# A change to a kernel

A Trainium2 kernel in raw Bass. Each change is traced through the code before it is run; then its result is given, and at the end why.

## The inputs

From the reference program:

~~~python
D_MODEL = 1024
BATCH = 1
SEQ = 512
DEPTH = 2
D_CONV = D_MODEL
CONV_WIDTH = 3
RET_HEADS = 4
RET_QK_DIM = 128
RET_V_DIM = 256
RET_QK = RET_HEADS * RET_QK_DIM
RET_V = RET_HEADS * RET_V_DIM
CHUNK = 128
ROPE_BASE = 10000.0
D_FF = 4 * D_MODEL
EPS = 1e-6
MAX_START = 1024
IN_SIZES = (D_CONV, D_CONV, D_CONV, RET_QK, RET_QK, RET_V, RET_V, D_MODEL, D_MODEL)
D_IN = 3 * D_CONV + 2 * RET_QK + 2 * RET_V + 2 * D_MODEL
DEPTH_2 = 1
GRID_W = 64
CTX_LEN = 256
N_MIXERS = 2
N_MOD = 6
NORM_EPS = 1e-6
NA_HEADS = 16
NA_HEAD_DIM = D_MODEL // NA_HEADS
NA_WIN_H = 8
NA_WIN_W = 16
HY_FILTER_WIDTH = 64
HY_EMB_DIM = 33
HY_BANDS = (HY_EMB_DIM - 1) // 2
HY_SHORT_WIDTH = 3
HY_DECAY_TARGET = 1e-2
HY_SHORT_DECAY_PCT = 0.3
HY_LONG_DECAY_PCT = 1.5
D_FF_2 = 2816
FFN_CONV_WIDTH = 3
_drawn_inputs = setup_inputs
def setup_inputs(seed=0):
    out = dict(first_inputs(seed))
    for name, value in second_inputs(seed + 1).items():
        if name != "x":
            out[name + "_2"] = value
    return out
def setup_inputs(seed=0):
    import zlib
    import numpy as np
    out = dict(_drawn_inputs(seed))
    spreads = {}
    factors = {'ret_norm': 6.576,
     'norm_final': 2.727,
     'l0_norm1_2': 7.842,
     'l0_na_q_gain_2': 8.0,
     'l0_na_k_gain_2': 8.0,
     'l0_na_rpb_2': 8.0,
     'l0_ffn_conv_b_2': 31.567,
     'l0_norm2_2': 8.0}
    for name, (base, spread) in spreads.items():
        noise = np.random.default_rng([zlib.crc32(name.encode()), seed]).standard_normal(out[name].shape)
        drawn = base * np.exp(spread * noise) if base else spread * noise
        out[name] = __import__('jax').numpy.asarray(drawn.astype(out[name].dtype))
    for name, factor in factors.items():
        out[name] = (out[name] * factor).astype(out[name].dtype)
    return out
~~~

## The kernel

This version passes the check below. Parts that the changes do not touch are left out, as marked.

~~~python
from contextlib import ExitStack
import numpy as np
import concourse.bass as bass
from concourse import mybir
F32 = mybir.dt.float32
F32R = mybir.dt.float32r
I32 = mybir.dt.int32
ACT = mybir.ActivationFunctionType
ALU = mybir.AluOpType
AX_X = mybir.AxisListType.X
P = 128
D = 1024
DT = D // P
S = 512
DEPTH = 2
EPS = 1e-6
RING = 4
BLK = DT * P
RH, RQK, RV = 4, 128, 256
TOK = S // P
ROPE_BASE = 10000.0
FF = 4 * D
FF_GROUPS = FF // D
V_WIDE = 512
V_TILES = D // V_WIDE
QK_JOBS = 2 * RH
V_JOBS = RH * RV // P
G_JOBS = RH * RV // P
PAIR_JOBS = 2 * DT
CONV_JOBS = 3 * DT
O_JOBS = DT
JOB_V = 0
JOB_QK = JOB_V + V_JOBS
JOB_G = JOB_QK + QK_JOBS
JOB_RET = JOB_G + G_JOBS
JOB_CONV = JOB_RET + PAIR_JOBS
JOB_MIX = JOB_CONV + CONV_JOBS
JOB_O = JOB_MIX + PAIR_JOBS
JOB_FF = JOB_O + O_JOBS
FF_GROUP_JOBS = 2 * DT
LAYER_JOBS = JOB_FF + FF_GROUPS * FF_GROUP_JOBS
TILE_H = 0
TILE_V = TILE_H + DT
TILE_QK = TILE_V + V_JOBS
TILE_OG = TILE_QK + QK_JOBS
TILE_BZ = TILE_OG + DT
TILE_MIX = TILE_BZ + DT
TILE_H2 = TILE_MIX + DT
TILE_FF = TILE_H2 + DT
LAYER_TILES = TILE_FF + FF_GROUPS * DT
EV_G = 0
EV_RET = EV_G + G_JOBS
EV_CONV = EV_RET + DT
EV_MIX = EV_CONV + DT
EV_FF = EV_MIX + DT
EV_LAYER = EV_FF + FF_GROUPS * DT
MOD_TILES = 6 * DT
MOD_LAYER = MOD_TILES // DEPTH
MOD_GROUP = MOD_LAYER // FF_GROUPS
MOD_CTX = 2 * DT * MOD_GROUP // MOD_TILES
MOD_REST = MOD_GROUP - MOD_CTX
MOD_GROUPS = MOD_TILES // MOD_GROUP
MOD_ORDER = [t for g in range(MOD_GROUPS) for t in
             [g * MOD_CTX + s for s in range(MOD_CTX)] + [2 * DT + g * MOD_REST + s for s in range(MOD_REST)]]
CTX = 256
GRID_W, GRID_H = 64, S // 64
NH, HD = 16, 64
WIN = 16
CT = CTX // P
QUARTERS = 4
QT_TILES = DT // QUARTERS
QT_HEADS = NH // QUARTERS
KEYS = 256
KEY0 = [0, 64, 192, 256]
KIND = [0, 1, 1, 2]
REAL = [slice(0, 192), slice(0, KEYS), slice(64, KEYS)]
REAL_KEYS = [s.stop - s.start for s in REAL]
MASKS = sum(REAL_KEYS)
MASK_OFF = [0, REAL_KEYS[0], REAL_KEYS[0] + REAL_KEYS[1]]
UNIT_KEYS = KEYS + CTX
BIAS_LEN = 3 * UNIT_KEYS
REACH_COLS = 32
REACH = REACH_COLS * GRID_H
TOEPLITZ_OFF = [REACH - 192, 0, 0]
V_STARTS = [0, 64, 192, 320, 384]
VA, VB, VC, VD, VE, VX0, VX1 = range(7)
V_COLS = QT_TILES * P
CHUNK_COLS = [[KEYS, KEYS + P, 64, 0], [KEYS, KEYS + P, 0, 128], [KEYS, KEYS + P, 128, 0], [KEYS, KEYS + P, 64, 128]]
SHARED_V = [VB, VD]
OWN_V = [[(VA, slice(0, 64)), (VC, slice(0, P))], [(VC, slice(0, P)), (VE, slice(64, P))]]
QT_JOBS = 3 * QT_TILES
QT_UNITS = QT_HEADS * TOK
ITEMS = 3 * QT_TILES
MASKED = 1e30
BIG = 3e38
# ... lines 96 to 98 left out
ATT_JOB = DEPTH * LAYER_JOBS
ATT_ROUND = ATT_JOB // RING
WO_ROUND = ATT_ROUND + QUARTERS * QT_JOBS // RING
FF2_ROUND = WO_ROUND + DT // RING
ATT_TILE = DEPTH * LAYER_TILES
ATT_EV = DEPTH * EV_LAYER
# ... lines 105 to 107 left out
PAR_RET = PAR_NORM2 + DT
PAR_CONV = PAR_RET + DT
PAR_LAYER = PAR_CONV + 3 * DT
PAR_FINAL = DEPTH * PAR_LAYER
PAR_N1 = PAR_FINAL + DT
PAR_N2 = PAR_N1 + DT
PAR_QG = PAR_N2 + DT
PAR_KG = PAR_QG + 1
PAR_CONV2 = PAR_KG + 1
PAR_CB2 = PAR_CONV2 + 3 * FF2_T
PAR_BMOD = PAR_CB2 + FF2_T
PAR_BCTX = PAR_BMOD + 2 * MOD_TILES
PAR_FREQ = PAR_BCTX + 4 * DT
PAR_COND = PAR_FREQ + 1
PARAMS = -(-(PAR_COND + 2 * DT) // 8) * 8
HALF_PI = float(np.pi / 2)
PI_LOW = 3.1415925
INV_2PI = float(1.0 / (2.0 * np.pi))
TWO_PI_1 = 6.28125
TWO_PI_2 = 1.9350051879882812e-03
TWO_PI_3 = float(2 * np.pi - 6.28125 - 1.9350051879882812e-03)
ROUND_MAGIC = 12582912.0
def build(nc, x, ctx_in, weights, mod_weights, params, positions, decay, key_mask, rpb, block_ones, ident, out):
    ROUNDS = weights.shape[0] // RING
    X_PARTS, X_PART = DT // 2, 2
    LATE = 3
    ctx = ExitStack()
    with ctx:
        sem = lambda name: ctx.enter_context(nc.semaphore(name))
        KB = 1024
        base = -(-nc.sbuf_base // 64) * 64
        def at(name, offset, shape, dt=F32):
            return nc.alloc_sbuf_tensor_at(name, [P, *shape], dt, offset=base + offset)
        def pair(name, offset):
            return (at(name + "_hi", offset, [DT, S], F32R), at(name + "_lo", offset + 16 * KB, [DT, S], F32R),
                    at(name + "_hi_f", offset, [DT, S]), at(name + "_lo_f", offset + 16 * KB, [DT, S]))
        X = at("X", 0, [DT, S])
        H_hi, H_lo, Hf, Hlf = pair("H", 16 * KB)
        A_hi, A_lo, Af, Alf = pair("A", 48 * KB)
        B_hi, B_lo, Bf, Blf = pair("B", 80 * KB)
        C_hi, C_lo, Cf, Clf = pair("C", 112 * KB)
# ... lines 149 to 152 left out
        rope = at("rope", 200 * KB, [2, S])
        par = at("par", 204 * KB, [PARAMS])
        ones = at("ones", 204 * KB + 4 * PARAMS, [P])
        mod = at("mod", 204 * KB + 4 * PARAMS + 512, [2 * MOD_TILES])
        cond = at("cond", 204 * KB + 4 * PARAMS + 512 + 8 * MOD_TILES, [DT, 2])
# ... lines 158 to 160 left out
        E = at("E", 104 * KB, [4, S])
        ROOT, SUMSQ = 2, 3
        ctx_acc = at("ctx_acc", 106 * KB, [MOD_CTX, P])
        mod_w = at("mod_w", 80 * KB, [MOD_GROUP, BLK])
        ST = at("ST", 112 * KB, [3, 2, S], F32R)
# ... lines 166 to 168 left out
        z_pos = at("z_pos", 124 * KB, [S], I32)
# ... lines 170 to 198 left out
        MIN, SUM, INV, IDLE = 0, 3, 6, 9
        SCORE_BANKS, TURN_BANKS = (4, 5, 0), (6, 7, 1)
        ps = ctx.enter_context(nc.psum_tensor("ps", [P, 8, 512], F32))
        NORM_BANK, MOD_BANK = 4, 5
        RET_BANKS, VAR_BANK = (4, 5, 1), 0
        O_BANKS = (6, 2)
# ... lines 205 to 211 left out
        ss_ready = sem("ss_ready")
# ... lines 213 to 223 left out
        x_squared = sem("x_squared")
# ... lines 225 to 228 left out
        par_loaded = sem("par_loaded")
        decay_loaded = sem("decay_loaded")
        angles_ready = sem("angles_ready")
        sines_ready = sem("sines_ready")
        cond_sig = sem("cond_sig")
        mod_loaded = sem("mod_loaded")
        mod_summed = sem("mod_summed")
# ... lines 236 to 264 left out
        by_group = mod[:, :].rearrange("p (g s w) -> p g s w", s=MOD_GROUP, w=2)
        def vector(which, m=0, who=0):
            if who:
                return mod_ctx[:, (which * DT + m) * 2:(which * DT + m) * 2 + 1]
            at_tile = MOD_ORDER.index(which * DT + m)
            return mod[:, at_tile * 2:at_tile * 2 + 1]
        def all_of(which, who=0):
            if who:
                return mod_ctx[:, 2 * which * DT:2 * (which + 1) * DT].rearrange(
                    "p (g s w) -> p g s w", s=MOD_CTX, w=2)[:, :, :, 0]
            if which < 2:
                g = which * DT // MOD_CTX
                return by_group[:, g:g + DT // MOD_CTX, 0:MOD_CTX, 0]
            g = (which - 2) * DT // MOD_REST
            return by_group[:, g:g + DT // MOD_REST, MOD_CTX:, 0]
        block = ctx.enter_context(nc.Block())
        @block.sync
        def _(sp):
# ... lines 283 to 285 left out
            for q in range(RING):
                sp.dma_start(w_raw[:, q, :], weights[q]).then_inc(w_loaded[q], 16)
            def load_rounds(first, last):
                with sp.Fori(first, last) as i:
                    for q in range(RING):
                        sp.wait_ge(w_lo_ready, i * RING + (q - RING + 1))
                        sp.dma_start(w_raw[:, q, :], weights[i * RING + q]).then_inc(w_loaded[q], 16)
# ... lines 293 to 301 left out
        def _(pool):
            def low(n, q):
                pool.wait_ge(w_hi_ready, n + 1)
                nc.gpsimd.tensor_tensor(w_lo[:, q, :], w_raw[:, q, :], w_hi[:, q, :].bitcast(F32),
                                        ALU.subtract).then_inc(w_lo_ready, 1)
            def low_rounds(first, last):
                with pool.Fori(first, last) as i:
                    for q in range(RING):
                        low(i * RING + q, q)
            low_rounds(0, ATT_ROUND)
            with pool.Fori(0, QUARTERS // 2) as b:
                for half in range(2):
# ... lines 314 to 316 left out
                    for hh in range(QT_HEADS):
# ... lines 318 to 321 left out
                        for kind in range(3):
# ... lines 323 to 325 left out
                            last = nc.gpsimd.tensor_tensor(
                                bias[:, side, o:o + n], mask_sb[:, MASK_OFF[kind]:MASK_OFF[kind] + n],
                                toeplitz[:, side, t:t + n], ALU.subtract)
                        last.then_inc(bias_ready, 1)
            low_rounds(WO_ROUND, ROUNDS)
        @block.tensor
        def _(pe):
            def product(dst, w, xs, start, stop):
                for a, (l, r) in enumerate(((0, 0), (0, 1), (1, 0))):
                    mm = nc.tensor.matmul(dst, w[l], xs[r], start=start and a == 0, stop=stop and a == 2)
                return mm
            def job(n, q, hi, lo, tiles, kt=DT):
                pe.wait_ge(w_lo_ready, n + 1)
                pe.wait_ge(bank_free, n + 1)
                for k in range(kt):
                    if tiles is not None:
                        pe.wait_ge(tiles_ready, tiles + (k + 1))
                    mm = product(ps[:, q, :], (w_hi[:, q, k * P:(k + 1) * P], w_lo[:, q, k * P:(k + 1) * P]),
                                 (hi[:, k, :], lo[:, k, :]), k == 0, k == kt - 1)
                mm.then_inc(jobs_done, 1)
            def jobs(n0, count, hi, lo, tiles, kt=DT, before=None):
                with pe.Fori(0, count // RING) as i:
                    for q in range(RING):
                        if before is not None and q == 0:
                            pe.wait_ge(*before)
                        job(n0 + i * RING + q, q, hi, lo, tiles, kt)
            def norm_sum(v):
                pe.wait_ge(ss_ready, v + 1)
                nc.tensor.matmul(ps[:, NORM_BANK, :], ones[:, :], E[:, SUMSQ, :], start=True,
                                 stop=True).then_inc(ms_ready, 1)
            def value_jobs(n0, tiles):
                pe.wait_ge(bank_free, n0 + RING)
# ... lines 358 to 369 left out
            def attention(L):
                pe.wait_ge(tiles_ready, L * LAYER_TILES + TILE_OG)
                def scores(u):
                    h, j = divmod(u, TOK)
                    if u >= 3:
                        pe.wait_ge(st_ready, L * 16 + (u - 2))
                    k_tile = slice(j * P, (j + 1) * P)
                    product(ps[:, RET_BANKS[u % 3], 0:S - j * P], (A_hi[:, RH + h, k_tile], A_lo[:, RH + h, k_tile]),
                            (A_hi[:, h, j * P:S], A_lo[:, h, j * P:S]), True, True).then_inc(sc_ready, 1)
                def values(u):
                    h, j = divmod(u, TOK)
                    pe.wait_ge(st_ready, L * 16 + (u + 1))
                    if j == 0 and h >= 2:
                        pe.wait_ge(o_copied, L * RH + (h - 1))
                    n = S - j * P
                    for t in range(2):
                        v = slice((2 * h + t) * P, (2 * h + t + 1) * P)
                        mm = product(ps[:, O_BANKS[h % 2] + t, j * P:S], (V_hi[:, j, v], V_lo[:, j, v]),
                                     (ST[:, u % 3, 0, 0:n], ST[:, u % 3, 1, 0:n]), j == 0, j == TOK - 1)
                    mm.then_inc(pv_done, 1)
                def variance(h):
                    pe.wait_ge(o_copied, L * RH + (h + 1))
                    if h:
                        pe.wait_ge(dev_ready, L * RH + h)
                    nc.tensor.matmul(ps[:, VAR_BANK, :], ones[:, :], Alf[:, h, :], start=True, stop=False)
                    nc.tensor.matmul(ps[:, VAR_BANK, :], ones[:, :], Alf[:, RH + h, :], start=False,
                                     stop=True).then_inc(var_ready, 1)
                units = RH * TOK
                scores(0)
                scores(1)
                for u in range(units):
                    if u + 2 < units:
                        scores(u + 2)
                    values(u)
                    if u % TOK == 1 and u > TOK:
                        variance(u // TOK - 1)
                variance(RH - 1)
            pe.sem_inc(jobs_done, RING)
            pe.sem_inc(bank_free, RING)
            pe.sem_inc(mod_used, 1)
            with pe.Fori(0, DEPTH) as L:
                n = L * LAYER_JOBS
                tiles = L * LAYER_TILES
                norm_sum(2 * L)
                value_jobs(n + JOB_V, tiles + TILE_H)
                jobs(n + JOB_QK, QK_JOBS, H_hi, H_lo, tiles + TILE_H)
                attention(L)
                jobs(n + JOB_G, G_JOBS, H_hi, H_lo, tiles + TILE_H, before=(dev_ready, L * RH + RH))
                with pe.Fori(0, PAIR_JOBS // RING) as i:
                    for q in range(RING):
# ... lines 420 to 432 left out
                with pe.Fori(0, FF_GROUPS // 2) as g2:
                    for half, (hi, lo) in enumerate(((A_hi, A_lo), (C_hi, C_lo))):
# ... lines 435 to 437 left out
                        jobs(ng + DT, DT, hi, lo, tiles + TILE_FF + g2 * (2 * DT) + half * DT)
                        pe.wait_ge(mod_summed, L * FF_GROUPS + g + 1)
                        for s in range(MOD_GROUP):
                            nc.tensor.matmul(ps[:, MOD_BANK, bass.ds((g * MOD_GROUP + s) * 2, 2)], mod_w[:, s, 0:P],
# ... lines 442 to 449 left out
            nc.tensor.matmul(ps[:, MOD_BANK, 0:CTX], ones[:, :], ctx_sum[:, :], start=True,
                             stop=True).then_inc(ctx_ms_ready, 1)
            pe.wait_ge(late_loaded, 16 * LATE)
            def quarter(b, half):
                n0 = b * (2 * QT_JOBS) + (ATT_JOB + half * QT_JOBS)
                item0 = b * (2 * ITEMS) + half * ITEMS
                def slot(s):
                    return (half * QT_JOBS + s) % RING
                def head_sums(i):
                    width = CTX if i in (2, 4) else S
                    pe.wait_ge(sq_ready, item0 + (i + 1))
                    if i >= 2:
                        pe.wait_ge(hn_root, item0 + (i - 1))
                    nc.tensor.matmul(ps[:, 4 + i % 2, 0:width], block_sb[:, :], prob[:, i % 2, 0:width],
                                     start=True, stop=True).then_inc(hn_ready, 1)
                def ctx_product(s, t, col):
                    q = slot(s)
                    pe.wait_ge(w_lo_ready, n0 + (s + 1))
                    for k in range(DT):
                        pe.wait_ge(hc_ready, k + 1)
                        mm = product(ps[:, 6 + t, col:col + CTX],
                                     (w_hi[:, q, k * P:(k + 1) * P], w_lo[:, q, k * P:(k + 1) * P]),
                                     (HC_hi[:, k, :], HC_lo[:, k, :]), k == 0, k == DT - 1)
                    return mm
                def ctx_keys(s, t):
                    ctx_product(s, t, 0).then_inc(kc_mm, 1)
                def turn_values():
                    pe.wait_ge(vt_ready, (b * 2 + half) * QT_TILES + QT_TILES)
                    for tile in range(7):
                        for t in range(QT_TILES):
                            if tile < len(V_STARTS):
                                src = vt[:, t, V_STARTS[tile]:V_STARTS[tile] + P]
                            else:
                                src = vt_ctx[:, t, (tile - 5) * P:(tile - 4) * P]
                            c = (tile % 2) * V_COLS + t * P
                            mm = nc.tensor.transpose(ps[:, 4 + tile // 2, c:c + P], src, ident_sb[:, :])
                        if tile % 2 or tile == 6:
                            mm.then_inc(v_mm, 1)
# ... lines 488 to 511 left out
                def scores(u):
                    hh, i = divmod(u, TOK)
                    t, rows = hh // 2, slice(HD * (hh % 2), HD * (hh % 2) + HD)
                    qs = (q_hi[rows, t, i * P:(i + 1) * P], q_lo[rows, t, i * P:(i + 1) * P])
                    step = S - KEY0[i]
                    first = t * (S + CTX) + KEY0[i]
                    ks = [x[rows, first:first + 2 * step].rearrange("p (a n) -> p a n", n=step)[:, :, 0:KEYS]
                          for x in (k_hi, k_lo)]
                    product(ps[:, SCORE_BANKS[u % 3], :], qs, ks, True, True).then_inc(s_ready, 1)
                def turn(u):
                    pe.wait_ge(prob_ready, unit0 + (u + 1))
                    for c, at_col in enumerate(CHUNK_COLS[u % TOK]):
                        mm = nc.tensor.transpose(ps[:, TURN_BANKS[u % 3], c * P:(c + 1) * P],
                                                 prob[:, u % 3, at_col:at_col + P], ident_sb[:, :])
                    mm.then_inc(turned, 1)
# ... lines 527 to 568 left out
        def _(act):
            act.dma_start(par[:, :], params).then_inc(par_loaded, 16)
            act.dma_start(z_pos[:, :], positions).then_inc(par_loaded, 16)
            def ahead(r, q):
                s = (q + RING - 1) % RING
                m = r if q == 0 else r + 1
                if isinstance(m, int) and m >= ROUNDS:
                    return
                act.wait_ge(w_loaded[s], (m + 1) * 16)
                act.wait_ge(jobs_done, m * RING + (s + 1))
                nc.scalar.activation(w_hi[:, s, :], w_raw[:, s, :], ACT.Copy).then_inc(w_hi_ready, 1)
            def phase(r0, rounds, epilogue=None, per_body=1):
                with act.Fori(0, rounds // per_body) as i:
                    for s in range(per_body * RING):
                        r, q = r0 + i * per_body + s // RING, s % RING
                        ahead(r, q)
                        if epilogue is not None:
                            epilogue(r, i, s)
            def evacuate(r, q, func, dst):
                act.wait_ge(jobs_done, r * RING + (q + 1 + RING))
                nc.scalar.activation(dst, ps[:, q, :], func).then_inc(ev_ready, 1)
            def gates(dst):
                def epilogue(r, i, s):
                    if s % 2 == 0:
                        evacuate(r, s, ACT.Sigmoid, dst[:, s, :])
                return epilogue
            def root(v):
                act.wait_ge(ms_ready, v + 1)
                nc.scalar.activation(E[:, ROOT, :], ps[:, NORM_BANK, :], ACT.Sqrt, bias=eps[:, :],
                                     scale=1.0 / D).then_inc(rt_ready, 1)
            def first_high(q):
                act.wait_ge(w_loaded[q], 16)
                nc.scalar.activation(w_hi[:, q, :], w_raw[:, q, :], ACT.Copy).then_inc(w_hi_ready, 1)
            def high_parts(v, shift=None):
                for m in range(DT):
                    act.wait_ge(h_scaled, v * DT + (m + 1))
                    if shift is None:
                        high = nc.scalar.activation(H_hi[:, m, :], Hlf[:, m, :], ACT.Copy)
                    else:
                        high = nc.scalar.activation(H_hi[:, m, :], Hlf[:, m, :], ACT.Identity, bias=vector(shift, m))
                    high.then_inc(h_high, 1)
            act.wait_ge(par_loaded, 32)
            nc.scalar.activation(cond[:, :, :], par[:, PAR_COND:PAR_COND + 2 * DT], ACT.Sigmoid).then_inc(cond_sig, 1)
            for j in range(X_PARTS):
                part = slice(j * X_PART, (j + 1) * X_PART)
                act.wait_ge(x_loaded[j], 16)
                nc.scalar.activation(Hf[:, part, :], X[:, part, :], ACT.Square).then_inc(x_squared, 1)
            act.dma_start(decay_sb[:, :, :], decay).then_inc(decay_loaded, 16)
            act.wait_ge(angles_ready, 1)
            nc.scalar.activation(rope[:, 0, :], Cf[:, 4, :], ACT.Sin).then_inc(sines_ready, 1)
            nc.scalar.activation(rope[:, 1, :], Cf[:, 5, :], ACT.Sin).then_inc(sines_ready, 1)
            first_high(0)
            root(0)
            for q in range(1, RING - 1):
                first_high(q)
            with act.Fori(0, DEPTH) as L:
                r = L * (LAYER_JOBS // RING)
                high_parts(2 * L)
                phase(r + JOB_V // RING, (V_JOBS + QK_JOBS) // RING)
                for h in range(RH):
                    act.wait_ge(pv_done, L * (RH * TOK) + TOK * (h + 1))
                    for t in range(2):
                        nc.scalar.activation(Clf[:, 2 * h + t, :], ps[:, O_BANKS[h % 2] + t, :], ACT.Copy)
                        sq = nc.scalar.activation(Alf[:, h + RH * t, :], ps[:, O_BANKS[h % 2] + t, :], ACT.Square)
                    sq.then_inc(o_copied, 1)
                    act.wait_ge(var_ready, L * RH + (h + 1))
                    nc.scalar.activation(Af[:, h, :], ps[:, VAR_BANK, :], ACT.Sqrt, bias=eps[:, :],
                                         scale=1.0 / RV).then_inc(dev_ready, 1)
# ... lines 637 to 639 left out
                def conv_in(r, i, s):
                    if s % 3 == 0:
                        evacuate(r, s % RING, ACT.Copy, Cf[:, s % RING, :])
# ... lines 643 to 647 left out
                with act.Fori(0, FF_GROUPS) as g:
                    rg = r + JOB_FF // RING + g * (FF_GROUP_JOBS // RING)
                    act.wait_ge(mod_used, L * FF_GROUPS + g + 1)
                    act.dma_start(mod_w[:, :, :], mod_weights[L * FF_GROUPS + g]).then_inc(mod_loaded, 16)
                    phase(rg, DT // RING, lambda r, i, s: evacuate(r, s, ACT.Relu, E[:, s, :]))
                    phase(rg + DT // RING, DT // RING)
# ... lines 654 to 656 left out
            act.wait_ge(jobs_done, ATT_JOB + RING)
            act.wait_ge(mod_used, DEPTH * FF_GROUPS + 1)
            act.dma_start(mask_sb[:, :], key_mask).then_inc(late_loaded, 16)
            act.dma_start(block_sb[:, :], block_ones).then_inc(late_loaded, 16)
# ... lines 661 to 663 left out
            for m in range(DT):
                act.wait_ge(xn_ready, m + 1)
                nc.scalar.activation(Hf[:, m, :], X[:, m, :], ACT.Square).then_inc(xn_squared, 1)
            root(2 * DEPTH + 1)
            act.wait_ge(ctx_ms_ready, 1)
# ... lines 669 to 679 left out
                def place(s):
                    n = half * QT_JOBS + s
                    return r0 + n // RING, n % RING
# ... lines 683 to 695 left out
                def head_roots(i):
                    width = CTX if i in (2, 4) else S
                    act.wait_ge(hn_ready, item0 + (i + 1))
                    if i >= 2:
                        act.wait_ge(item_ready, item0 + (i - 1))
                    nc.scalar.activation(head_root[:, i % 2, 0:width], ps[:, 4 + i % 2, 0:width], ACT.Sqrt,
                                         bias=eps[:, :], scale=1.0 / HD).then_inc(hn_root, 1)
                def exponentials(u):
                    s = u % 3
                    act.wait_ge(min_ready, unit0 + (u + 1 + 2 * TOK))
                    nc.scalar.activation(prob[:, s, :], prob[:, s, :], ACT.Exp,
                                         bias=stat[:, MIN + s:MIN + s + 1], scale=-1.0,
                                         accum_out=stat[:, SUM + s:SUM + s + 1]).then_inc(exp_ready, 1)
                def copy_turned(u):
                    act.wait_ge(turned, unit0 + (u + 1))
                    nc.scalar.activation(pt[:, (u // 2) % 2, :, u % 2, :],
                                         ps[:, TURN_BANKS[u % 3], :].rearrange("p (c n) -> p c n", n=P),
                                         ACT.Copy).then_inc(pt_ready, 1)
# ... lines 714 to 748 left out
            for g, kt in enumerate(FF2_GROUPS):
                def gate(r, i, s):
                    if s % 2:
                        return
                    t = s // 2
                    act.wait_ge(jobs_done, r * RING + (s + 1 + RING))
                    nc.scalar.activation(gated[:, t, 1:S + 1], ps[:, s, :], ACT.Copy).then_inc(ev_ready, 1)
                    m = i * 2 + (m0 + t)
                    act.wait_ge(conv_ready, m + 1)
                    nc.scalar.activation(conv[:, t, :], conv[:, t, :], ACT.Gelu,
                                         bias=par[:, bass.ds(m + PAR_CB2, 1)]).then_inc(ev_ready, 1)
                phase(r, 2 * kt // RING, gate)
                if g < len(FF2_GROUPS) - 1:
# ... lines 762 to 770 left out
        def _(dve):
            fence = dve.drain
            V = nc.vector
            def split(whole, hi, lo, ready=tiles_ready):
                fence()
                V.tensor_copy(hi, whole)
                fence()
                V.tensor_tensor(lo, whole, hi.bitcast(F32), ALU.subtract).then_inc(ready, 1)
            def column(base, L, m=0):
                return par[:, bass.ds(L * PAR_LAYER + m + base, 1)]
            def job_done(r, q):
                dve.wait_ge(jobs_done, r * RING + (q + 1 + RING))
            def sum_squares(m, first):
                fence()
                V.tensor_tensor(E[:, 0, :], X[:, m, :], X[:, m, :], ALU.mult)
                fence()
                if first:
                    return V.tensor_copy(E[:, SUMSQ, :], E[:, 0, :])
                return V.tensor_tensor(E[:, SUMSQ, :], E[:, SUMSQ, :], E[:, 0, :], ALU.add)
            def norm(v, gain):
                dve.wait_ge(rt_ready, v + 1)
                V.reciprocal(E[:, ROOT, :], E[:, ROOT, :])
                fence()
                def scaled(m):
                    V.scalar_tensor_tensor(out=Hlf[:, m, :], in0=X[:, m, :], scalar=gain(m),
                                           in1=E[:, ROOT, :], op0=ALU.mult, op1=ALU.mult).then_inc(h_scaled, 1)
                def low(m):
                    dve.wait_ge(h_high, v * DT + (m + 1))
                    V.tensor_tensor(H_lo[:, m, :], Hlf[:, m, :], H_hi[:, m, :].bitcast(F32),
                                    ALU.subtract).then_inc(tiles_ready, 1)
                scaled(0)
                for m in range(DT):
                    if m + 1 < DT:
                        scaled(m + 1)
                    low(m)
            def add_to_stream(r, i, q, squares=False, first=False):
                job_done(r, q)
                m = i * RING + q
                add = V.tensor_tensor(X[:, m, :], X[:, m, :], ps[:, q, :], ALU.add)
                add.then_inc(bank_free, 1)
                if squares:
                    return sum_squares(m, first)
            V.memset(ones[:, :], 1.0)
            V.memset(eps[:, :], EPS)
            def add_square(m):
                fence()
                if m == 0:
                    return V.tensor_copy(E[:, SUMSQ, :], Hf[:, 0, :])
                return V.tensor_tensor(E[:, SUMSQ, :], E[:, SUMSQ, :], Hf[:, m, :], ALU.add)
            dve.wait_ge(par_loaded, 32)
            V.tensor_copy(Cf[:, 0, :], z_pos[:, :])
            fence()
            V.tensor_scalar(Cf[:, 0, :], Cf[:, 0, :], par[:, PAR_FREQ:PAR_FREQ + 1], None, ALU.mult)
            for which, shift in ((0, 0.25), (1, 0.0)):
                fence()
                V.tensor_scalar(Cf[:, 1, :], Cf[:, 0, :], INV_2PI, shift, ALU.mult, ALU.add)
                fence()
                V.tensor_scalar(Cf[:, 1, :], Cf[:, 1, :], ROUND_MAGIC, None, ALU.add)
                fence()
                V.tensor_scalar(Cf[:, 1, :], Cf[:, 1, :], -ROUND_MAGIC, None, ALU.add)
                fence()
                V.scalar_tensor_tensor(out=Cf[:, 2, :], in0=Cf[:, 1, :], scalar=-TWO_PI_1, in1=Cf[:, 0, :],
                                       op0=ALU.mult, op1=ALU.add)
                fence()
                V.scalar_tensor_tensor(out=Cf[:, 3, :], in0=Cf[:, 1, :], scalar=-TWO_PI_2, in1=Cf[:, 2, :],
                                       op0=ALU.mult, op1=ALU.add)
                fence()
                V.scalar_tensor_tensor(out=Cf[:, 2, :], in0=Cf[:, 1, :], scalar=-TWO_PI_3, in1=Cf[:, 3, :],
                                       op0=ALU.mult, op1=ALU.add)
                fence()
                if which == 0:
                    V.tensor_scalar(Cf[:, 2, :], Cf[:, 2, :], HALF_PI, None, ALU.add)
                    fence()
                V.tensor_scalar(Cf[:, 4 + which, :], Cf[:, 2, :], PI_LOW, -PI_LOW, ALU.min, ALU.max)
            fence()
            V.tensor_scalar(Cf[P // 2:P, 5, :], Cf[P // 2:P, 5, :], -1.0, None, ALU.mult).then_inc(angles_ready, 1)
            dve.wait_ge(cond_sig, 1)
            V.tensor_tensor(cond[:, :, :].rearrange("p k c -> p (k c)"), cond[:, :, :].rearrange("p k c -> p (k c)"),
                            par[:, PAR_COND:PAR_COND + 2 * DT], ALU.mult)
            for m in range(DT):
                if m % X_PART == 0:
                    dve.wait_ge(x_squared, m // X_PART + 1)
                last = add_square(m)
            last.then_inc(ss_ready, 1)
            with dve.Fori(0, DEPTH) as L:
                r = L * (LAYER_JOBS // RING)
                norm(2 * L, lambda m: column(PAR_NORM1 + m, L))
                for i in range(V_JOBS // RING):
                    job_done(r + (JOB_V // RING + i), RING - 1)
                    for t in range(TOK):
                        bank = ps[:, i * TOK + t, :].rearrange("p (h v) -> p h v", v=RV)
                        V.tensor_reduce(small[:, 0:2], bank, AX_X, ALU.add)
                        fence()
                        V.tensor_scalar(small[:, 2:4], small[:, 0:2], -1.0 / RV, None, ALU.mult)
                        fence()
                        for h in range(2):
                            last = V.tensor_scalar(Cf[:, 0, h * RV:(h + 1) * RV], bank[:, h, :],
                                                   small[:, 2 + h:3 + h], None, ALU.add)
                        if i == 0:
                            last.then_inc(bank_free, 2)
                        cols = slice(i * 512, (i + 1) * 512)
                        split(Cf[:, 0, :], V_hi[:, t, cols], V_lo[:, t, cols])
                fence()
                dve.wait_ge(sines_ready, 2)
                dve.wait_ge(decay_loaded, 16)
                with dve.Fori(0, QK_JOBS // RING) as i:
# ... lines 877 to 949 left out
                for i in range(O_JOBS // RING):
                    for q in range(RING):
                        last = add_to_stream(r + (JOB_O // RING + i), i, q, True, i == 0 and q == 0)
                last.then_inc(ss_ready, 1)
                norm(2 * L + 1, lambda m: column(PAR_NORM2 + m, L))
                def ff_up(n_ev, hi, lo, lo_f):
                    with dve.Fori(0, DT // RING) as i:
                        for q in range(RING):
                            m = i * RING + q
                            dve.wait_ge(ev_ready, n_ev + i * RING + (q + 1))
                            V.tensor_tensor(lo_f[:, m, :], E[:, q, :], ps[:, q, :], ALU.mult).then_inc(bank_free, 1)
                            split(lo_f[:, m, :], hi[:, m, :], lo[:, m, :])
                def ff_down(rg, last_group):
                    if not last_group:
                        with dve.Fori(0, DT // RING) as i:
                            for q in range(RING):
                                add_to_stream(rg + i, i, q)
                        return
                    for i in range(DT // RING):
                        for q in range(RING):
                            last = add_to_stream(rg + i, i, q, True, i == 0 and q == 0)
                    last.then_inc(ss_ready, 1)
                def mod_sums(g):
                    dve.wait_ge(mod_loaded, (L * FF_GROUPS + g + 1) * 16)
                    for who, tiles, acc in ((1, MOD_CTX, ctx_acc[:, :, :]), (0, MOD_GROUP, mod_w[:, :, 0:P])):
                        V.tensor_scalar(acc, mod_w[:, 0:tiles, 0:P], cond[:, 0, who:who + 1], None, ALU.mult)
                        for k in range(1, DT):
                            fence()
                            last = V.scalar_tensor_tensor(out=acc, in0=mod_w[:, 0:tiles, k * P:(k + 1) * P],
                                                          scalar=cond[:, k, who:who + 1], in1=acc,
                                                          op0=ALU.mult, op1=ALU.add)
                    last.then_inc(mod_summed, 1)
                for g in range(FF_GROUPS):
                    rg = r + (JOB_FF + g * FF_GROUP_JOBS) // RING
                    ff_up(L * EV_LAYER + (EV_FF + g * DT),
                          *((A_hi, A_lo, Alf) if g % 2 == 0 else (C_hi, C_lo, Clf)))
                    mod_sums(g)
                    ff_down(rg + DT // RING, g == FF_GROUPS - 1)
                dve.wait_ge(mod_used, L * FF_GROUPS + (FF_GROUPS + 1))
                lanes = L * (2 * MOD_LAYER)
                V.tensor_tensor(mod[:, bass.ds(lanes, 2 * MOD_LAYER)], ps[:, MOD_BANK, 0:2 * MOD_LAYER],
                                par[:, bass.ds(lanes + PAR_BMOD, 2 * MOD_LAYER)], ALU.add)
                lanes = L * (2 * DT)
                V.tensor_tensor(mod_ctx[:, bass.ds(lanes, 2 * DT)], ps[:, MOD_BANK, 2 * MOD_LAYER:2 * MOD_LAYER + 2 * DT],
                                par[:, bass.ds(lanes + PAR_BCTX, 2 * DT)], ALU.add)
            def by_column(ap):
                return ap.rearrange("p (r c) -> p c r", c=GRID_W)
            def in_columns(ap):
                return ap.rearrange("p (c r) -> p c r", r=GRID_H)
# ... lines 999 to 1005 left out
            V.tensor_scalar(gains[:, 3 * DT:3 * DT + 1], par[:, PAR_QG:PAR_QG + 1], -HD ** -0.5, None, ALU.mult)
            dve.wait_ge(rt_ready, 2 * DEPTH + 1)
            V.reciprocal(E[:, ROOT, :], E[:, ROOT, :])
            fence()
            for m in range(DT + 1):
# ... lines 1011 to 1014 left out
                if m:
                    dve.wait_ge(xn_squared, m)
                    last = add_square(m - 1)
            last.then_inc(ss_ready, 1)
            dve.wait_ge(ctx_squared, 1)
            V.tensor_reduce(ctx_sum[:, :], ctx_sq[:, :, :].rearrange("p k t -> p t k"), AX_X,
                            ALU.add).then_inc(ctx_ss_ready, 1)
            def adaptive(v, gain0, shift, columns_order):
                dve.wait_ge(rt_ready, v + 1)
                V.reciprocal(E[:, ROOT, :], E[:, ROOT, :])
                fence()
                def scaled(m):
                    src, rstd, dst = X[:, m, :], E[:, ROOT, :], Hlf[:, m, :]
                    if columns_order:
                        src, rstd, dst = by_column(src), by_column(rstd), in_columns(dst)
                    V.scalar_tensor_tensor(out=dst, in0=src, scalar=gains[:, gain0 + m:gain0 + m + 1], in1=rstd,
                                           op0=ALU.mult, op1=ALU.mult).then_inc(h_scaled, 1)
                def low(m):
                    dve.wait_ge(h_high, (v - 1) * DT + (m + 1))
                    V.scalar_tensor_tensor(out=H_lo[:, m, :], in0=Hlf[:, m, :], scalar=vector(shift, m),
                                           in1=H_hi[:, m, :].bitcast(F32), op0=ALU.add,
                                           op1=ALU.subtract).then_inc(tiles_ready, 1)
# ... lines 1037 to 1061 left out
            def quarter(b, half):
# ... lines 1063 to 1066 left out
                def item(i):
# ... lines 1068 to 1078 left out
                    mul = V.scalar_tensor_tensor(out=whole, in0=src, scalar=q_gain if s < 2 else k_gain,
                                                 in1=head_root[:, i % 2, 0:width], op0=ALU.mult, op1=ALU.mult)
                    mul.then_inc(kc_read if is_ctx else bank_free, 1)
                    split(whole, hi, lo, item_ready)
                def least(u):
                    hh, i = divmod(u, TOK)
                    s, o = u % 3, KIND[i] * UNIT_KEYS
                    if i == 0:
                        dve.wait_ge(bias_ready, (b * 2 + half) * QT_HEADS + (hh + 1))
                    dve.wait_ge(s_ready, unit0 + (u + 1))
                    V.memset(stat[:, IDLE + s:IDLE + s + 1], 0.0)
                    V.tensor_tensor_reduce(prob[:, s, :], ps[:, SCORE_BANKS[s], :], bias[:, hh % 2, o:o + UNIT_KEYS],
                                           1.0, BIG, ALU.add, ALU.min, stat[:, MIN + s:MIN + s + 1]).then_inc(min_ready, 1)
                def divide(u):
                    s = u % 3
                    dve.wait_ge(exp_ready, unit0 + (u + 1))
                    V.reciprocal(stat[:, INV + s:INV + s + 1], stat[:, SUM + s:SUM + s + 1])
                    fence()
                    V.tensor_scalar(prob[:, s, :], prob[:, s, :], stat[:, INV + s:INV + s + 1], None,
                                    ALU.mult).then_inc(prob_ready, 1)
                def output(hh):
                    rows = slice(HD * (hh % 2), HD * (hh % 2) + HD)
                    m = (b * 2 + half) * QT_TILES + hh // 2
                    dve.wait_ge(o_ready, (b * 2 + half) * QT_HEADS + (hh + 1))
                    V.tensor_copy(A_hi[rows, m, :], ps[rows, 2 + hh % 2, :])
                    fence()
                    V.tensor_tensor(A_lo[rows, m, :], ps[rows, 2 + hh % 2, :], A_hi[rows, m, :].bitcast(F32),
                                    ALU.subtract).then_inc(o_split, 1)
# ... lines 1107 to 1174 left out
def tiles_of(w):
    k, m = w.shape
    return w.reshape(k // P, P, m // P, P).transpose(2, 1, 0, 3).reshape(m // P, P, k)
def columns(v):
    return np.ascontiguousarray(v.reshape(-1, P).T)
# ... lines 1180 to 1194 left out
def decay_table():
    log_gamma = np.log1p(-np.exp2(-5.0 - np.arange(RH)))
    rel = np.arange(S)[None, :] - np.arange(P)[:, None]
    t = np.where(rel >= 0, np.exp(log_gamma[:, None, None] * np.maximum(rel, 0)), 0.0) * RQK ** -0.5
    return np.ascontiguousarray(t.transpose(1, 0, 2).astype(np.float32))
def stream_of_features(x):
    return np.ascontiguousarray(x.T.reshape(-1, P, x.shape[0]).transpose(1, 0, 2))
# ... lines 1202 to 1217 left out
def key_masks():
    masks = []
    for tile, kind in ((0, 0), (1, 1), (3, 2)):
        qc = tile * (P // GRID_H) + np.arange(P) // GRID_H
        kc = (KEY0[tile] + np.arange(KEYS)) // GRID_H
        first = np.clip(qc - WIN // 2, 0, GRID_W - WIN)[:, None]
        masks.append(np.where((kc >= first) & (kc < first + WIN), 0.0, MASKED)[:, REAL[kind]])
    return np.concatenate(masks, 1).astype(np.float32)
def toeplitz_biases(rpb):
    reach_left = WIN // 2
    cq, rq = np.arange(P) // GRID_H, np.arange(P) % GRID_H
    cl, rk = np.arange(REACH) // GRID_H - reach_left, np.arange(REACH) % GRID_H
    wide = np.pad(rpb, ((0, 2), (0, 0), (P // GRID_H, P // GRID_H + REACH_COLS)))
    dr = rk[None, :] - rq[:, None] + GRID_H - 1
    dc = cl[None, :] - cq[:, None] + WIN - 1 + P // GRID_H
    return np.ascontiguousarray(wide[:, dr, dc])
def parameters(a):
# ... lines 1235 to 1238 left out
    cond = np.stack([columns(a["c_2"][0]), columns(a["c_ctx_2"])], 2).reshape(P, -1)
    parts = layers + [
        columns(a["norm_final"]), columns(a["l0_norm1_2"]), columns(a["l0_norm2_2"]),
        np.tile(a["l0_na_q_gain_2"], 2)[:, None], np.tile(a["l0_na_k_gain_2"], 2)[:, None],
        columns(a["l0_ffn_conv_w_2"].reshape(-1)), columns(a["l0_ffn_conv_b_2"]),
        np.repeat(columns(a["l0_b_mod_2"])[:, MOD_ORDER], 2, axis=1),
        np.repeat(columns(a["l0_b_mod_2"])[:, :2 * DT], 2, axis=1), np.tile(freq, 2)[:, None], cond]
    p = np.concatenate(parts, 1)
    return np.pad(p, ((0, 0), (0, PARAMS - p.shape[1])))
def kernel(**inputs):
# ... lines 1249 to 1270 left out
    args = [nc.dram_tensor(name, v.shape, mybir.dt.from_np(v.dtype), kind="ExternalInput").ap()
            for name, v in arrays.items()]
    out = nc.dram_tensor("out", (P, DT, S), F32, kind="ExternalOutput").ap()
# ... lines 1274 to 1277 left out
~~~

## The check

Each version is built for the chip and then run in the instruction-level simulator with its race detector on. The run must end, and the outputs must be finite and agree with the reference within bounds. A version can fail by a data race, a semaphore race, a deadlock, NaN or inf, wrong values, a read of memory that it has not written, or a refusal by the build. The simulator fills memory that was never written with NaN and refuses most reads of bytes that still belong to an earlier tile.

## Change 1, to the kernel above

~~~diff
--- before.py
+++ after.py
@@ -407,7 +407,7 @@
             pe.sem_inc(jobs_done, RING)
             pe.sem_inc(bank_free, RING)
             pe.sem_inc(mod_used, 1)
-            with pe.Fori(0, DEPTH) as L:
+            for L in range(DEPTH):
                 n = L * LAYER_JOBS
                 tiles = L * LAYER_TILES
                 norm_sum(2 * L)
@@ -614,17 +614,19 @@
                 act.wait_ge(x_loaded[j], 16)
                 nc.scalar.activation(Hf[:, part, :], X[:, part, :], ACT.Square).then_inc(x_squared, 1)
             act.dma_start(decay_sb[:, :, :], decay).then_inc(decay_loaded, 16)
-            act.wait_ge(angles_ready, 1)
-            nc.scalar.activation(rope[:, 0, :], Cf[:, 4, :], ACT.Sin).then_inc(sines_ready, 1)
-            nc.scalar.activation(rope[:, 1, :], Cf[:, 5, :], ACT.Sin).then_inc(sines_ready, 1)
             first_high(0)
             root(0)
             for q in range(1, RING - 1):
                 first_high(q)
-            with act.Fori(0, DEPTH) as L:
+            for L in range(DEPTH):
                 r = L * (LAYER_JOBS // RING)
                 high_parts(2 * L)
-                phase(r + JOB_V // RING, (V_JOBS + QK_JOBS) // RING)
+                phase(r + JOB_V // RING, 1)
+                if L == 0:
+                    act.wait_ge(angles_ready, 1)
+                    nc.scalar.activation(rope[:, 0, :], Cf[:, 4, :], ACT.Sin).then_inc(sines_ready, 1)
+                    nc.scalar.activation(rope[:, 1, :], Cf[:, 5, :], ACT.Sin).then_inc(sines_ready, 1)
+                phase(r + JOB_V // RING + 1, (V_JOBS + QK_JOBS) // RING - 1)
                 for h in range(RH):
                     act.wait_ge(pv_done, L * (RH * TOK) + TOK * (h + 1))
                     for t in range(2):
@@ -817,44 +819,51 @@
                 if m == 0:
                     return V.tensor_copy(E[:, SUMSQ, :], Hf[:, 0, :])
                 return V.tensor_tensor(E[:, SUMSQ, :], E[:, SUMSQ, :], Hf[:, m, :], ALU.add)
-            dve.wait_ge(par_loaded, 32)
-            V.tensor_copy(Cf[:, 0, :], z_pos[:, :])
+            def rope_angles():
+                dve.wait_ge(par_loaded, 32)
+                V.tensor_copy(Cf[:, 0, :], z_pos[:, :])
+                fence()
+                V.tensor_scalar(Cf[:, 0, :], Cf[:, 0, :], par[:, PAR_FREQ:PAR_FREQ + 1], None, ALU.mult)
+                for which, shift in ((0, 0.25), (1, 0.0)):
+                    fence()
+                    V.tensor_scalar(Cf[:, 1, :], Cf[:, 0, :], INV_2PI, shift, ALU.mult, ALU.add)
+                    fence()
+                    V.tensor_scalar(Cf[:, 1, :], Cf[:, 1, :], ROUND_MAGIC, None, ALU.add)
+                    fence()
+                    V.tensor_scalar(Cf[:, 1, :], Cf[:, 1, :], -ROUND_MAGIC, None, ALU.add)
+                    fence()
+                    V.scalar_tensor_tensor(out=Cf[:, 2, :], in0=Cf[:, 1, :], scalar=-TWO_PI_1, in1=Cf[:, 0, :],
+                                           op0=ALU.mult, op1=ALU.add)
+                    fence()
+                    V.scalar_tensor_tensor(out=Cf[:, 3, :], in0=Cf[:, 1, :], scalar=-TWO_PI_2, in1=Cf[:, 2, :],
+                                           op0=ALU.mult, op1=ALU.add)
+                    fence()
+                    V.scalar_tensor_tensor(out=Cf[:, 2, :], in0=Cf[:, 1, :], scalar=-TWO_PI_3, in1=Cf[:, 3, :],
+                                           op0=ALU.mult, op1=ALU.add)
+                    fence()
+                    if which == 0:
+                        V.tensor_scalar(Cf[:, 2, :], Cf[:, 2, :], HALF_PI, None, ALU.add)
+                        fence()
+                    V.tensor_scalar(Cf[:, 4 + which, :], Cf[:, 2, :], PI_LOW, -PI_LOW, ALU.min, ALU.max)
+                fence()
+                V.tensor_scalar(Cf[P // 2:P, 5, :], Cf[P // 2:P, 5, :], -1.0, None, ALU.mult).then_inc(angles_ready, 1)
+            pair_sum = lambda dst, a, b: V.tensor_tensor(Hf[:, dst:dst + 2, :], Hf[:, a:a + 2, :], Hf[:, b:b + 2, :], ALU.add)
+            dve.wait_ge(x_squared, 2)
+            pair_sum(0, 0, 2)
+            dve.wait_ge(x_squared, X_PARTS)
+            pair_sum(4, 4, 6)
             fence()
-            V.tensor_scalar(Cf[:, 0, :], Cf[:, 0, :], par[:, PAR_FREQ:PAR_FREQ + 1], None, ALU.mult)
-            for which, shift in ((0, 0.25), (1, 0.0)):
-                fence()
-                V.tensor_scalar(Cf[:, 1, :], Cf[:, 0, :], INV_2PI, shift, ALU.mult, ALU.add)
-                fence()
-                V.tensor_scalar(Cf[:, 1, :], Cf[:, 1, :], ROUND_MAGIC, None, ALU.add)
-                fence()
-                V.tensor_scalar(Cf[:, 1, :], Cf[:, 1, :], -ROUND_MAGIC, None, ALU.add)
-                fence()
-                V.scalar_tensor_tensor(out=Cf[:, 2, :], in0=Cf[:, 1, :], scalar=-TWO_PI_1, in1=Cf[:, 0, :],
-                                       op0=ALU.mult, op1=ALU.add)
-                fence()
-                V.scalar_tensor_tensor(out=Cf[:, 3, :], in0=Cf[:, 1, :], scalar=-TWO_PI_2, in1=Cf[:, 2, :],
-                                       op0=ALU.mult, op1=ALU.add)
-                fence()
-                V.scalar_tensor_tensor(out=Cf[:, 2, :], in0=Cf[:, 1, :], scalar=-TWO_PI_3, in1=Cf[:, 3, :],
-                                       op0=ALU.mult, op1=ALU.add)
-                fence()
-                if which == 0:
-                    V.tensor_scalar(Cf[:, 2, :], Cf[:, 2, :], HALF_PI, None, ALU.add)
-                    fence()
-                V.tensor_scalar(Cf[:, 4 + which, :], Cf[:, 2, :], PI_LOW, -PI_LOW, ALU.min, ALU.max)
+            pair_sum(0, 0, 4)
             fence()
-            V.tensor_scalar(Cf[P // 2:P, 5, :], Cf[P // 2:P, 5, :], -1.0, None, ALU.mult).then_inc(angles_ready, 1)
-            dve.wait_ge(cond_sig, 1)
-            V.tensor_tensor(cond[:, :, :].rearrange("p k c -> p (k c)"), cond[:, :, :].rearrange("p k c -> p (k c)"),
-                            par[:, PAR_COND:PAR_COND + 2 * DT], ALU.mult)
-            for m in range(DT):
-                if m % X_PART == 0:
-                    dve.wait_ge(x_squared, m // X_PART + 1)
-                last = add_square(m)
-            last.then_inc(ss_ready, 1)
-            with dve.Fori(0, DEPTH) as L:
+            V.tensor_tensor(E[:, SUMSQ, :], Hf[:, 0, :], Hf[:, 1, :], ALU.add).then_inc(ss_ready, 1)
+            for L in range(DEPTH):
                 r = L * (LAYER_JOBS // RING)
                 norm(2 * L, lambda m: column(PAR_NORM1 + m, L))
+                if L == 0:
+                    rope_angles()
+                    dve.wait_ge(cond_sig, 1)
+                    V.tensor_tensor(cond[:, :, :].rearrange("p k c -> p (k c)"), cond[:, :, :].rearrange("p k c -> p (k c)"),
+                                    par[:, PAR_COND:PAR_COND + 2 * DT], ALU.mult)
                 for i in range(V_JOBS // RING):
                     job_done(r + (JOB_V // RING + i), RING - 1)
                     for t in range(TOK):
@@ -959,32 +968,34 @@
                             dve.wait_ge(ev_ready, n_ev + i * RING + (q + 1))
                             V.tensor_tensor(lo_f[:, m, :], E[:, q, :], ps[:, q, :], ALU.mult).then_inc(bank_free, 1)
                             split(lo_f[:, m, :], hi[:, m, :], lo[:, m, :])
-                def ff_down(rg, last_group):
-                    if not last_group:
-                        with dve.Fori(0, DT // RING) as i:
-                            for q in range(RING):
-                                add_to_stream(rg + i, i, q)
-                        return
-                    for i in range(DT // RING):
-                        for q in range(RING):
-                            last = add_to_stream(rg + i, i, q, True, i == 0 and q == 0)
-                    last.then_inc(ss_ready, 1)
-                def mod_sums(g):
-                    dve.wait_ge(mod_loaded, (L * FF_GROUPS + g + 1) * 16)
+                def mod_step(g, k):
+                    if k == 0:
+                        dve.wait_ge(mod_loaded, (L * FF_GROUPS + g + 1) * 16)
                     for who, tiles, acc in ((1, MOD_CTX, ctx_acc[:, :, :]), (0, MOD_GROUP, mod_w[:, :, 0:P])):
-                        V.tensor_scalar(acc, mod_w[:, 0:tiles, 0:P], cond[:, 0, who:who + 1], None, ALU.mult)
-                        for k in range(1, DT):
+                        if k == 0:
+                            step = V.tensor_scalar(acc, mod_w[:, 0:tiles, 0:P], cond[:, 0, who:who + 1], None, ALU.mult)
                             fence()
-                            last = V.scalar_tensor_tensor(out=acc, in0=mod_w[:, 0:tiles, k * P:(k + 1) * P],
+                        else:
+                            step = V.scalar_tensor_tensor(out=acc, in0=mod_w[:, 0:tiles, k * P:(k + 1) * P],
                                                           scalar=cond[:, k, who:who + 1], in1=acc,
                                                           op0=ALU.mult, op1=ALU.add)
-                    last.then_inc(mod_summed, 1)
+                    return step
+                def ff_down(rg, g):
+                    last_group = g == FF_GROUPS - 1
+                    for m in range(DT):
+                        step = mod_step(g, m)
+                        if m == DT - 1:
+                            step.then_inc(mod_summed, 1)
+                        last = add_to_stream(rg + m // RING, m // RING, m % RING, last_group, m == 0)
+                        if not last_group:
+                            fence()
+                    if last_group:
+                        last.then_inc(ss_ready, 1)
                 for g in range(FF_GROUPS):
                     rg = r + (JOB_FF + g * FF_GROUP_JOBS) // RING
                     ff_up(L * EV_LAYER + (EV_FF + g * DT),
                           *((A_hi, A_lo, Alf) if g % 2 == 0 else (C_hi, C_lo, Clf)))
-                    mod_sums(g)
-                    ff_down(rg + DT // RING, g == FF_GROUPS - 1)
+                    ff_down(rg + DT // RING, g)
                 dve.wait_ge(mod_used, L * FF_GROUPS + (FF_GROUPS + 1))
                 lanes = L * (2 * MOD_LAYER)
                 V.tensor_tensor(mod[:, bass.ds(lanes, 2 * MOD_LAYER)], ps[:, MOD_BANK, 0:2 * MOD_LAYER],
~~~

### Trace

1. Hunks in order.
   - PE: `with pe.Fori(0, DEPTH) as L` becomes `for L in range(DEPTH)`, so `n` and `tiles` become integers.
   - ACT: the `angles_ready` wait and both Sin activations (`Cf` tiles 4 and 5 into `rope`, `sines_ready`) move from before `first_high(0)` to after the first value round of layer 0. L is unrolled and the first phase is split 1 + 3.
   - DVE head: the angle code becomes `rope_angles()`, called after `norm(0)`. The `cond` product moves after it. The serial sum of squares becomes a tree in `Hf`. L is unrolled.
   - DVE feed-forward: `mod_sums` and `ff_down` merge. `mod_step(g, m)` precedes each add to `X[:, m, :]`. This touches `mod_w`, `ctx_acc`, `E`, `mod_summed`, `mod_loaded`, `bank_free`.

2. Integer L. `phase` forms `r0 + i * per_body + s // RING`; the unchanged tail already adds to an iteration register there. `ahead` returns early only for an integer m >= ROUNDS, but in the layers m is at most ATT_ROUND, which is below ROUNDS, so rounds are not skipped. The split gives Fori(0,1) and Fori(0,3): r0 = 0, then 1, 2, 3, equal to (8+8)//4 = 4 rounds. `mod_weights[L * FF_GROUPS + g]` is 0+g, then 4+g. In the norms `bass.ds(L * PAR_LAYER + m + base, 1)` now has an integer start, an ordinary slice of one column. The closures `column`, `mod_step` and the norm lambda run inside their own trip, so they see the right L. Hidden lines of `value_jobs` and `attention_stream` also use these values; they are partly left out.

3. Is the tree complete? X_PARTS = 4 and X_PART = 2, so `x_squared` >= 2 means tiles 0..3 are squared. `pair_sum(0, 0, 2)` makes tile 0 = 0+2 and tile 1 = 1+3. After `x_squared` >= 4, `pair_sum(4, 4, 6)` makes 4+6 and 5+7. A fence follows, `pair_sum(0, 0, 4)`, a fence, then `Hf[:, 0, :]` + `Hf[:, 1, :]` into SUMSQ. All eight tiles count once. The first two pair sums touch disjoint tiles, so they need no fence between. `H_hi` shares these bytes, but ACT overwrites them only in `high_parts(0)`, after `h_scaled`, which DVE raises after the tree. Inputs and outputs start at partition 0, in SBUF. Closed.

4. Removed wait: does `norm(0)` read `par` before DVE waits on `par_loaded`? It does read `column(PAR_NORM1 + m, L)` before the wait inside `rope_angles`. ACT, however, runs `act.wait_ge(par_loaded, 32)` before every Square, and DVE waits `x_squared` >= 4. The chain is DMA, ACT, `x_squared`, DVE. The kernel orders by such chains elsewhere: PE reads `w_hi` having waited only `w_lo_ready`, which Pool raises after waiting `w_hi_ready`. The 32 is the full count of two DMAs, as the Trainium skill's DMA page demands. The order holds.

5. `eps`: ACT formerly met `angles_ready` before `root(0)`, which ordered the memset of `eps`. Now the chain is memset, tree, `ss_ready`, PE matmul, `ms_ready`, ACT. Fences lie between the memset and the `ss_ready` increment, so the memset is finished. `ones` is read by PE after `ss_ready` directly. Both are covered.

6. Lifetime of `Cf` and `z_pos`. C starts at 112 KB: `Cf` tiles 0..5 end at 124 KB and `z_pos` is 124 to 126 KB. Between the old and new places DVE runs the tree (`Hf`, `E`) and `norm(0)` (`Hlf`, `H_lo`, `E`, `X`); ACT writes `E`, `H_hi` and `w_hi`. None is in C by the printed addresses. After `rope_angles`, the value code writes only `Cf[:, 0, :]` as scratch; ACT reads tiles 4 and 5. The QK code follows `dve.wait_ge(sines_ready, 2)`, so tiles 4 and 5 stay until both Sins finish.

7. Can the moved Sin deadlock? ACT: `high_parts(0)`, then ahead(0,0) needing `jobs_done` >= 4, which PE's initial RING gives; ahead(0,1..3) need 5, 6, 7, from round-0 value jobs. Those need the four high parts (first_high 0..2 plus ahead(0,0)), `tiles_ready` from `norm(0)`, and the initial `bank_free` of 4. Then ACT waits `angles_ready`, which DVE raises after `norm(0)` with no need of PE's jobs. `cond_sig` comes early on ACT. DVE's i = 1 value trip waits `jobs_done` 12, needing round-1 slot 3 from ahead(1,0), after the Sins. DVE reaches `sines_ready` only after that trip. No cycle is formed by the printed waits.

8. Arithmetic of `mod_step`. MOD_GROUP = 6, MOD_CTX = 2. At k = 0, who = 1 reads `mod_w[:, 0:2, 0:P]` into `ctx_acc`, a fence, then who = 0 overwrites `mod_w[:, 0:6, 0:P]` in place, a fence. So the context copy sees raw weights. For k = 1..7 the chunk k is never overwritten, and the two accumulators are disjoint. All eight k are run, m = 0..7.

9. Is each accumulator's read-after-write fenced? The DRAIN of an ordinary op does not make this safe by the Trainium skill's VectorE page; a wait or an explicit fence is needed. Groups 0..2: step m, add, then `fence()`, then step m+1. Group 3: `add_to_stream` calls `sum_squares`, whose first act is `fence()`, so step m is closed before step m+1. `X[:, m, :]` is also fenced before its square. `E[:, 0, :]` is rewritten only after the next `sum_squares` fence; the SUMSQ update has that fence and one more before the following one. Closed at m = 0, middle and 7.

10. Completion at m = 7: `step.then_inc(mod_summed, 1)` sits on the who = 0 instruction; the who = 1 write of `ctx_acc` is immediately in front, with no fence between. Could PE see it late? The two run on VectorE, whose queue the Trainium skill calls strict FIFO; the existing value code likewise attaches `bank_free` to the second of two such ops. The increment fires on completion of the later one.

11. Aliasing: `ctx_acc` is 106 to 107 KB, inside `E[:, 1, :]` (106 to 108 KB). It is now accumulated across the adds. The last-group adds use E tiles 0 and 3 only. ff_up has read `E` before step 0. ACT writes `E[:, 1, :]` again after next-group up jobs, which PE issues after the `mod_summed` wait and the MOD matmuls. `mod_w` is 80 to 104 KB, clear of E; its refill waits `mod_used`. Not overwritten early.

12. Progress of feed-forward: PE's down jobs wait `w_lo_ready`, `tiles_ready` and `bank_free`, and `mod_summed` only after all eight. DVE m = 0..3 adds raise `bank_free` for jobs 4..7; m = 7's step needs no job 7. `mod_loaded` comes from a DMA issued before the up phase and needs only the previous group's MOD matmuls. ACT's down phase waits `w_loaded` and `jobs_done`. Round index `rg + m // RING` and bank `m % RING` match the former loops. `ss_ready` still rises once, on the last SUMSQ op.

13. Weighing. No fault found in the printed lines. The riskiest new access is the accumulator read across steps, closed by `if not last_group: fence()` and the opening fence of `sum_squares`; next is `par` read in `norm(0)`, closed by `act.wait_ge(par_loaded, 32)` ahead of the Squares. Left-out lines keep some doubt. Forecast: the version should pass.

Verdict before the run: it passes the check (chance of passing: 87 in 100).

### Result

The version passed the check. It also gave the right result on a Trainium2 chip.

## Why change 1 passed

A near version failed with a data race:

~~~text
RaceCondition: Single-core race (core 0)
WRITE(mod_w_80) without proper synchronization with prior op READ(mod_w_80) which is DVE instruction #393, but this WRITE is only synchronized with DVE instructions through #391.
Prior Instruction I-10144 : DVE TensorScalarPtr wait:S[mod_loaded]>=16 out=[dt.float32@ctx_acc_79_set:[[256, 128], [1, 256]]] in=[dt.float32@mod_w_80_set:[[6144, 128], [1024, 2], [1, 128]], dt.float32@cond_74_set+1:[[16, 128], [1, 1]]] op0=AluOpType.mult reverse0=False op1=AluOpType.bypass reverse1=False apply_transpose=False is_tensor_scalar_addr=False is_scalar_tensor_tensor=False is_tensor_tensor_scan=False negate_second_output=False 
[cut]
~~~

From that version to this one:

~~~diff
--- before.py
+++ after.py
@@ -975,4 +975,5 @@
                         if k == 0:
                             step = V.tensor_scalar(acc, mod_w[:, 0:tiles, 0:P], cond[:, 0, who:who + 1], None, ALU.mult)
+                            fence()
                         else:
                             step = V.scalar_tensor_tensor(out=acc, in0=mod_w[:, 0:tiles, k * P:(k + 1) * P],
~~~

The easiest place to break is the `k == 0` step of `mod_step`. For `who` = 1 it reads `mod_w[:, 0:tiles, 0:P]` (2 tiles) into `ctx_acc`. For `who` = 0 it then writes `mod_w[:, :, 0:P]`, over the bytes just read. Both run on VectorE, and the race detector wants the read finished before the write.

The line that keeps this is the `fence()`, which is `dve.drain`, inside the `k == 0` branch. The near version differs only by lacking it. Its message names the prior op, a TensorScalarPtr that reads `mod_w_80` and writes `ctx_acc_79` with op0 mult: the `who` = 1 step. The instruction that makes the `WRITE(mod_w_80)` is cut off, but the `who` = 0 step right behind that read is the only write of `mod_w` before the next drain.

The kernel before the change was covered differently: `mod_sums` ran the whole `who` = 1 chain first, with a `fence()` before each k from 1 to 7, so seven drains stood between that read and the overwrite. The change interleaves the two chains and loses them. For k of 1 and more the two instructions write disjoint accumulators and read chunk k, which neither writes, so no fence is needed between them.

The deciding rule, that a write after read between two VectorE instructions needs a drain or wait, comes from the message; the Trainium skill's measured cases are reads after writes.

The trace in hindsight. Step 8 decided it: it set the fence between the context read and the in-place overwrite, the exact pair of the near version. Step 9 closed the accumulator across steps.

Step 13 is incomplete in its ranking: "The riskiest new access is the accumulator read across steps". The near run shows another such access that it leaves out, the overwrite of chunk 0 after the context read at k = 0, closed by the branch's own `fence()`.

The pass settles, for the simulator, the doubts over the moved `par_loaded` wait (step 4), the moved Sin (step 7) and the unfenced `ctx_acc` write before `mod_summed` (step 10). Steps 2, 6 and 7 rested partly on left-out lines. Step 2 names `attention_stream`, which no printed line contains; the printed function is `attention`.

To carry over. When two loops that ran one after the other on VectorE are interleaved and one writes in place over the other's input, check that a drain or wait still separates the read from the overwrite at the first trip.
